# A change to a kernel

A Trainium2 kernel in raw Bass. Each change is traced through the code before it is run; then its result is given, and at the end why.

## The inputs

From the reference program:

~~~python
D_MODEL = 2048
BATCH = 1
SEQ = 256
DEPTH = 1
D_HGRN = D_MODEL // 2
HGRN_HEAD_DIM = 128
HGRN_HEADS = D_HGRN // HGRN_HEAD_DIM
D_CONV = D_MODEL - D_HGRN
D_MIX = D_HGRN + D_CONV
CONV_WIDTH = 3
CHUNK = 64
D_FF = -(-8 * D_MODEL // (3 * 256)) * 256
EPS = 1e-6
SPLIT_SIZES = (D_HGRN, D_HGRN, D_HGRN, D_HGRN, D_HGRN, D_CONV, D_CONV, D_CONV)
D_IN_PROJ = sum(SPLIT_SIZES)
SPLIT_OFFSETS = [int(o) for o in np.cumsum(SPLIT_SIZES)[:-1]]
N_HEADS_MLA = 8
Q_LORA_RANK = 512
KV_LORA_RANK = 512
QK_NOPE_DIM = 128
QK_ROPE_DIM = 64
QK_HEAD_DIM = QK_NOPE_DIM + QK_ROPE_DIM
V_HEAD_DIM = 128
MLA_WIDTH = N_HEADS_MLA * V_HEAD_DIM
N_HEADS_SB = 8
SB_HEAD_DIM = 128
SB_WIDTH = N_HEADS_SB * SB_HEAD_DIM
D_FF_2 = -(-8 * D_MODEL // (3 * 256)) * 256
D_IN = Q_LORA_RANK + KV_LORA_RANK + QK_ROPE_DIM + 3 * SB_WIDTH + 2 * D_MODEL
Q_BLOCK = 128
ROPE_THETA = 10000.0
_drawn_inputs = setup_inputs
def setup_inputs(seed=0):
    out = dict(first_inputs(seed))
    for name, value in second_inputs(seed + 1).items():
        if name != "x":
            out[name + "_2"] = value
    return out
def setup_inputs(seed=0):
    import zlib
    import numpy as np
    out = dict(_drawn_inputs(seed))
    spreads = {}
    factors = {'hgrn_norm_w': 6.934,
     'ffn_norm_w': 4.356,
     'final_norm_w': 2.677,
     'g_norm1_2': 7.138,
     'g_norm2_2': 4.209,
     'g_q_latent_2': 8.0,
     'g_kv_latent_2': 8.0,
     'g_q_head_2': 8.0,
     'g_k_head_2': 8.0}
    for name, (base, spread) in spreads.items():
        noise = np.random.default_rng([zlib.crc32(name.encode()), seed]).standard_normal(out[name].shape)
        drawn = base * np.exp(spread * noise) if base else spread * noise
        out[name] = __import__('jax').numpy.asarray(drawn.astype(out[name].dtype))
    for name, factor in factors.items():
        out[name] = (out[name] * factor).astype(out[name].dtype)
    return out
~~~

## The kernel

This version passes the check below. Parts that the changes do not touch are left out, as marked.

~~~python
from contextlib import ExitStack
import numpy as np
import concourse.bass as bass
from concourse import mybir
P = 128
S = 256
D = 2048
KT = D // P
EPS = 1e-6
BIG = -1.0e30
ALU = mybir.AluOpType
ACT = mybir.ActivationFunctionType
# ... lines 13 to 16 left out
RAW = 4
# ... lines 18 to 26 left out
KB = 1024
# ... lines 28 to 37 left out
class Tok:
# ... lines 39 to 43 left out
    def at(self):
        return self.queue.sem, self.queue.values[self.index]
class DmaTok:
# ... lines 47 to 51 left out
    def at(self):
        return self.sem, self.value
class Queue:
# ... lines 55 to 61 left out
    def do(self, fn, waits, cost=0.0, dma_sem=None):
        waits = list(waits) + self.held
# ... lines 64 to 78 left out
    def emit(self, eng):
        seen = {}
        for (fn, waits, dma_sem), counted in zip(self.ops, self.counted):
            for t in waits:
                sem, value = t.at()
# ... lines 84 to 94 left out
        self.t, self.r, self.free = t, r, []
# ... lines 96 to 98 left out
    def get(self, n=1):
        while len(self.items) < n:
            yield
        out = [self.items.pop(0) for _ in range(n)]
        return out[0] if n == 1 else out
    def put(self, slot, *toks):
        slot.free = list(toks)
# ... lines 106 to 110 left out
        self.tp = {}
# ... lines 112 to 115 left out
class Block:
    def __init__(self, tag, name, nb, groups, lhs, done, kts=None):
        self.tag, self.name, self.nb, self.groups = tag, name, nb, groups
        self.lhs, self.done = lhs, done
        self.kts = kts or [4 * g + i for g in groups for i in range(4)]
def two_block_kernel(nc, a, out, cut=None):
    ctx = ExitStack()
    with ctx:
# ... lines 124 to 128 left out
        def at(name, shape, dt, offset):
            assert offset + nbytes(shape) <= nc.sbuf_usable_end, (name, offset)
            return nc.alloc_sbuf_tensor_at(name, shape, dt, offset=offset)
# ... lines 132 to 135 left out
        def new(name, shape, dt=F32):
            return at(name, shape, dt, take(nbytes(shape)))
# ... lines 138 to 142 left out
        x = at("x", [P, 2, D], F32, x_at)
        hH = new("hH", [P, KT, S], F32R)
        hL = new("hL", [P, KT, S], F32R)
        ident = new("ident", [P, P])
# ... lines 147 to 154 left out
        adaF = new("adaF", [P, 96])
# ... lines 156 to 158 left out
        for i in range(NTMP):
            o = take(2 * KB)
            tmps.append(Slot(at(f"tmp{i}", [P, 512], F32, o), at(f"tmpr{i}", [P, 512], F32R, o)))
        tmp = Slots(tmps)
        ada_at = take(4 * KB)
        adacc = [at(f"adacc{i}", [P, 512], F32, ada_at + 2 * KB * i) for i in range(2)]
        arena = top[0]
        def ara(name, shape, dt=F32):
            return at(name, shape, dt, take(nbytes(shape)))
        mix_at = top[0]
        mH = ara("mH", [P, KT, S], F32R)
        mL = ara("mL", [P, KT, S], F32R)
        xT = at("xT", [P, KT, S], F32, mix_at)
        x0 = at("x0", [P, 2, D], F32, mix_at + 16 * KB)
        Qx = at("Qx", [P, 2, 1024], F32, x_at)
        Kx = at("Kx", [P, 2, 1024], F32, x_at + 8 * KB)
        qT = ara("qT", [P, 1024])
        TA = ara("TA", [P, 2048])
        TB = ara("TB", [P, 1024])
        ST = ara("ST", [P, 2, 4, P])
        sx_at = top[0]
        SX = ara("SX", [P, 2, 4, P])
        KC = at("KC", [P, 1024], F32, sx_at)
        Vv = ara("Vv", [P, 2, 512])
        Gg = ara("Gg", [P, 2, 512])
        U = ara("U", [P, 4, S + 2])
        msk = ara("msk", [P, 7, P], I32)
        top[0] = arena
        aH_at = top[0]
        aH = ara("aH", [P, 24, S], F32R)
        aL_at = top[0]
        aL = ara("aL", [P, 24, S], F32R)
        for t3, w, name in ((aH, whi, "xhi"), (aL, wlo, "xlo")):
            for i, kt in enumerate((20, 0, 4, 8)[:SPARE]):
                w.append(at(f"{name}{i}", [P, 2, 512], F32R, (aL_at if t3 is aL else aH_at) + kt * KB))
        fwB = ara("fwB", [P, D])
        gtB = ara("gtB", [P, D])
        top[0] = arena
        r1 = top[0]
        qn = ara("qn", [P, 8, S])
        kn = ara("kn", [P, 8, S])
        qr = ara("qr", [P, 8, S])
        kr = ara("kr", [P, 4, S])
        vm = ara("vm", [P, 2, 1024])
        yaH = at("yaH", [P, 8, S], F32R, r1)
        yaL = at("yaL", [P, 8, S], F32R, r1 + 8 * KB)
        ybH = at("ybH", [P, 8, S], F32R, r1 + 16 * KB)
        ybL = at("ybL", [P, 8, S], F32R, r1 + 24 * KB)
        ya_at = top[0]
        ya = ara("ya", [P, 8, S])
        r3 = top[0]
# ... lines 210 to 222 stand in the diff
        PE = Queue(sem("s_pe"))
        AC = Queue(sem("s_act"))
        VE = Queue(sem("s_dve"))
        PO = Queue(sem("s_pool"))
        SP = Queue(sem("s_sp"))
        def mm(o, lhsT, rhs, start, stop, waits=()):
            n = int(np.prod(o.shape[1:]))
            cost = n / 2390.0 if lhsT.dtype == F32R else max(4 * n / 2390.0, 0.218)
            return PE.do(lambda e: e.matmul(o, lhsT, rhs, start=start, stop=stop), waits, cost)
        def tr(o, i, waits=(), n=P):
            return PE.do(lambda e: e.transpose(o, i, ident[0:n, 0:n]), waits, 0.109)
        def act(o, i, func, waits=(), bias=0.0, scale=1.0, accum=None, n=512):
            cost = 0.1 + n * 8.4e-4 + (0.15 if accum is not None else 0.0)
            if accum is None:
                return AC.do(lambda e: e.activation(o, i, func, bias=bias, scale=scale), waits, cost)
            return AC.do(lambda e: e.activation(o, i, func, bias=bias, scale=scale, accum_out=accum), waits, cost)
        def acopy(o, i, waits=(), n=512):
            return AC.do(lambda e: e.copy(o, i), waits, 0.1 + n * 8.4e-4)
        def tt(o, p, q, op, waits=(), n=512):
            return VE.do(lambda e: e.tensor_tensor(o, p, q, op), waits, 0.08 + n * 1.05e-3)
        def stt(o, p, s, q, op0, op1, waits=(), n=512):
            return VE.do(lambda e: e.scalar_tensor_tensor(o, p, s, q, op0, op1), waits, 0.08 + n * 1.05e-3)
        def ts(o, p, s1, s2, op0, op1=None, waits=(), n=512):
            if op1 is None:
                return VE.do(lambda e: e.tensor_scalar(o, p, s1, None, op0), waits, 0.08 + n * 8e-4)
            return VE.do(lambda e: e.tensor_scalar(o, p, s1, s2, op0, op1), waits, 0.08 + n * 8e-4)
        def red(o, i, op, waits=(), n=512):
            return VE.do(lambda e: e.tensor_reduce(o, i, AX_X, op), waits, 0.08 + n * 1.05e-3)
        def recip(o, i, waits=()):
            return VE.do(lambda e: e.reciprocal(o, i), waits, 0.1)
        def vset(o, value, waits=()):
            return VE.do(lambda e: e.memset(o, value), waits, 0.1)
        def ppow(o, i, p, waits=()):
            return PO.do(lambda e: e.tensor_tensor(o, i, p, ALU.pow), waits, 0.35 + 0.17 * int(o.shape[-1]))
        def load(queue, o, i, s, value, waits=()):
            queue.do(lambda e: e.dma_start(o, i), waits, dma_sem=s)
            return DmaTok(s, value)
        def fence():
            return [Tok(q, len(q.ops) - 1, q.clock) for q in (PE, AC, VE, PO) if q.ops]
        def join(toks):
            for q in (PE, AC, VE, PO, SP):
# ... lines 264 to 297 left out
        VECS = load(AC, vec[:, :], a["vec"], sem("s_vec"), 16)
        s_late = sem("s_late")
        LATE = DmaTok(s_late, 64)
        s_ident = sem("s_ident")
        CONST = DmaTok(s_ident, 16)
        def load_late():
            load(SP, msk[:, :, :].rearrange("p a b -> p (a b)"), a["msk"], s_late, 0)
            load(SP, grope[:, :, :].rearrange("p a b -> p (a b)"), a["grope"].partition_broadcast(P), s_late, 0)
            load(SP, posi[:, :], a["pos"], s_late, 0)
            load(SP, freq[:, :], a["freq"].partition_broadcast(P), s_late, 0)
# ... lines 308 to 315 left out
        def sc(b, n=1):
            return stat[:, b:b + n]
# ... lines 318 to 321 left out
        def rsqrt(o, i, n, div, waits):
            t = ts(sc(i, n), sc(i, n), 1.0 / div, EPS, ALU.mult, ALU.add, waits, n=n)
# ... lines 324 to 326 left out
        def small_vectors():
# ... lines 328 to 333 left out
            T_LB.append(ts(sc(b_om, 16), sc(b_lb, 16), -1.0, 1.0, ALU.mult, ALU.add, [t], n=16))
# ... lines 335 to 339 left out
        after_unit = {}
        def issue():
            while len(unit_tok) < len(unit_src):
# ... lines 343 to 350 left out
                if u == 0:
                    for i in range(2):
                        sl = slice(512 * i, 512 * i + 512)
                        FIRST.append(load(SP, dst[:, sl], a[name][k][:, sl], sem(f"s_first{i}"), 16))
                    load_xT(1)
                    unit_tok.append(load(SP, dst[:, 1024:2048], a[name][k][:, 1024:2048], s_raw[0], 16))
                    load_xT(2)
                    continue
                unit_tok.append(load(SP, dst, a[name][k], s_raw[u % RAW], 16 * (u // RAW + 1), w))
                if u in after_unit:
                    after_unit[u]()
# ... lines 362 to 367 left out
        def ada_unit(j, g, u):
# ... lines 369 to 375 left out
            for k in range(4):
                src, ccol = raw[u % RAW][:, k, :], sc(b_c + 4 * g + k)
                if t is None:
                    t = ts(slot.t[:, :], src, ccol, None, ALU.mult, None, [unit_tok[u]] + T_C + slot.free)
                else:
                    t = stt(slot.t[:, :], src, ccol, slot.t[:, :], ALU.mult, ALU.add, [unit_tok[u], t])
# ... lines 382 to 387 left out
        def ada_sum(j, slot, t):
# ... lines 389 to 398 left out
            t1 = tt(v4(lo.t), v4(b.t), ident[:, :].unsqueeze(1).to_broadcast([P, 4, P]), ALU.mult, [tp, CONST])
            pst.put(b, t1)
            o = adaF[:, 4 * j:4 * j + 4]
            t2 = red(o, v4(lo.t), ALU.add, [t1])
            tmp.put(lo, t2)
            ada_ready[j] = tt(o, o, vc("b_ada", 4 * j, 4), ALU.add, [t2], n=4)
        def transposed(pieces, waits):
            yield from ripe(*waits)
            b = yield from pst.get()
            for k, src in enumerate(pieces):
                t = tr(b.t[:, P * k:P * k + P], src, list(waits) + [CONST] + b.free)
            return b, t
        def split_scaled(pieces, waits, n=S):
            for oh, _, src, scale in pieces:
                ta = act(oh, src, ACT.Copy, waits, scale=scale, n=n)
            for oh, ol, src, scale in pieces:
                t = stt(ol, src, scale, f(oh), ALU.mult, ALU.subtract, [ta], n=n)
            return t
        def split(oh, ol, src, waits, n=512):
            ta = acopy(oh, src, waits, n=n)
            return tt(ol, src, f(oh), ALU.subtract, [ta], n=n)
        def lhs_of(hi, lo, toks):
            return lambda kt, m: (hi[:, kt, :], lo[:, kt, :], toks.get((kt, m), toks.get(kt)))
# ... lines 422 to 425 left out
        XT_AT = (0, 2, 4, 8, 12, 16)
# ... lines 427 to 429 left out
        def load_xT(i):
            sl = slice(XT_AT[i], XT_AT[i + 1])
            t = load(SP, xT[:, sl, :], a["xT"][:, sl, :], s_x[i], 16)
            for kt in range(XT_AT[i], XT_AT[i + 1]):
                xT_tok[kt] = t
        X0 = []
        def load_x0(m):
            X0.append(load(SP, x0[:, m, :], a["x"][:, m, :], s_x0[m], 16))
        def stat_x0():
# ... lines 439 to 446 left out
            t = red(sc(b_r1, 2), sc(ssq, 8).rearrange("p (a b) -> p a b", a=2), ALU.add, [t], n=8)
            R1.append(rsqrt(b_r1, b_r1, 2, D, [t]))
        def prep_h1(k0, n=4):
            for kt in range(k0, k0 + n):
                h1Tok[kt] = split_scaled([(hH[:, kt, :], hL[:, kt, :], xT[:, kt, :], vc("attn_norm_w", kt))],
                                         [xT_tok[kt], VECS])
# ... lines 453 to 455 left out
        def evac_mix(kind, g):
            def go(acc, tp):
# ... lines 458 to 467 left out
                if kind in ("i", "gate"):
                    for m in range(2):
                        r = sc(b_r1 + m)
                        if kind == "i":
                            t = act(Vv[:, m, :], cs[m].t[:, :], ACT.Copy, w, scale=r)
                        else:
                            t = act(Gg[:, m, :], cs[m].t[:, :], ACT.Sigmoid, w, scale=r)
# ... lines 475 to 480 left out
                for m in range(2):
                    r, s = sc(b_r1 + m), ss[m]
                    if kind == "q":
                        t = act(s.t[:, :], cs[m].t[:, :], ACT.Sigmoid, [tp, R1[0]] + s.free, scale=r)
                        t = stt(s.t[:, :], cs[m].t[:, :], r, s.t[:, :], ALU.mult, ALU.mult, [t])
                    else:
                        t = act(s.t[:, :], cs[m].t[:, :], ACT.Copy, [tp, R1[0]] + s.free, scale=r)
                    acc.done(m, t)
                    toks.append(t)
                src, toks = toks, []
                for m in range(2):
                    b, t = yield from transposed([ss[m].t[:, P * k:P * k + P] for k in range(4)], [src[m]])
# ... lines 493 to 497 left out
                    elif kind in ("ff", "fb"):
                        z = int(kind == "ff")
                        act(tok_half(TA[:, 1024 * z:1024 * z + 1024], m), bv, ACT.Sigmoid, [t] + again)
                        t = act(tok_half(Kx[:, 1 - z, :], m), bv, ACT.Sigmoid, [], scale=-1.0)
# ... lines 502 to 506 left out
                    else:
# ... lines 508 to 512 left out
                        ty = split(mH[:, k:k + 4, P * m:P * m + P], mL[:, k:k + 4, P * m:P * m + P], v4(ys.t), [t])
                        tmp.put(ys, ty)
                        toks.append(ty)
                    pst.put(b, t)
                    toks.append(t)
                if kind in ("ff", "fb"):
                    z = int(kind == "ff")
                    yield
                    for hd in range(4):
                        col = (0 if z else 8) + 4 * g + hd
                        sl = slice(S * hd, S * hd + S)
                        o, k = TA[:, 1024 * z:1024 * z + 1024][:, sl], Kx[:, 1 - z, sl]
                        ts(o, o, sc(b_om + col), sc(b_lb + col), ALU.mult, ALU.add, [toks[-1]] + T_LB, n=S)
                        t = ts(k, k, sc(b_om + col), None, ALU.mult, None, [], n=S)
# ... lines 527 to 529 left out
                if kind == "b":
                    for kt in range(8 + 4 * g, 12 + 4 * g):
                        mixTok[kt] = toks[-2]
                G[kind] = toks
            return go
        def conv(g, toks):
            G = grp[g]
            G["y"] = {}
            for m in range(2):
                s = yield from tmp.get()
                ws = []
                for i in range(4):
                    kt = 4 * g + i
                    o = s.t[:, P * i:P * i + P]
                    sh = [U[:, i, P * m + d:P * m + d + P] for d in range(3)]
                    t = ts(o, sh[0], vc("conv_w", kt), None, ALU.mult, None, toks + T_U + s.free, n=P)
                    t = stt(o, sh[1], vc("conv_w", 8 + kt), o, ALU.mult, ALU.add, [t], n=P)
                    t = stt(o, sh[2], vc("conv_w", 16 + kt), o, ALU.mult, ALU.add, [t], n=P)
# ... lines 548 to 557 left out
        def hgrn(g):
# ... lines 559 to 569 left out
            upd.append(tt(KC[:, :], Kx[:, 0, :], Kx[:, 1, :], ALU.add, w + (G0["sx_free"] if g else []), n=1024))
# ... lines 571 to 636 left out
            if g == 1:
                X1.append(load(SP, x[:, :, :], a["x"], s_x1, 16, G["x_free"]))
# ... lines 639 to 646 left out
            for m in range(2):
                b = bs[m]
                for hd in range(4):
                    sl = slice(P * hd, P * hd + P)
                    mm(b.t[:, sl], ST[:, m, hd, :], Vv[:, m, sl], True, False,
                       [scores[0], scores[1]] + sx + G["i"] + b.free)
                    tp = mm(b.t[:, sl], SX[:, 1 - m, hd, :], Vv[:, 1 - m, sl], False, True)
                yield
                t = act(ss[m].t[:, :], b.t[:, :], ACT.Square, [tp] + ss[m].free)
                outs.append(red(sc(b_o + 4 * m, 4), v4(ss[m].t), ALU.add, [t]))
# ... lines 657 to 665 left out
            for p2 in range(2):
# ... lines 667 to 669 left out
                k0 = 4 * g + 2 * p2
                t = split_scaled([(mH[:, k0 + i, :], mL[:, k0 + i, :], b.t[:, S * i:S * i + S],
                                   vc("hgrn_norm_w", k0 + i)) for i in range(2)], [tp])
                pst.put(b, t)
                mixTok[k0] = mixTok[k0 + 1] = t
# ... lines 675 to 680 left out
        def resid1(j):
            def go(acc, tp):
                while not X1:
                    yield
                sl = slice(512 * j, 512 * j + 512)
                tv, ta = [], []
                for m in range(2):
                    c = acc.slots[m].t
                    tv.append(tt(x[:, m, sl], x[:, m, sl], c[:, :], ALU.add, [tp] + X1))
                    ta.append(act(c[:, :], x[:, m, sl], ACT.Square, [tv[m]], accum=sc(ssq + 4 * m + j)))
                    acc.done(m, ta[m])
                x_tok[j] = tv
                if j == 3:
                    t = red(sc(b_r2, 2), sc(ssq, 8).rearrange("p (a b) -> p a b", a=2), ALU.add, ta, n=8)
                    R2.append(rsqrt(b_r2, b_r2, 2, D, [t]))
                for p2 in range(2):
                    k0 = 4 * j + 2 * p2
                    b, tp = yield from transposed([x[:, m, P * kt:P * kt + P] for kt in (k0, k0 + 1)
# ... lines 699 to 701 left out
                    t = split_scaled([(hH[:, k0 + i, :], hL[:, k0 + i, :], b.t[:, S * i:S * i + S],
                                       vc("ffn_norm_w", k0 + i)) for i in range(2)], [tp])
                    pst.put(b, t)
                    h2Tok[k0] = h2Tok[k0 + 1] = t
            return go
        PARTS = ((0, 6), (6, 11))
        def ffn_blocks(tag, w_gu, w_dn, lhs, factor, first, last):
            blocks = []
            for part, (f0, f1) in enumerate(PARTS):
                toks, gates = {}, {}
                def gate(j, gates=gates):
                    def go(acc, tp):
# ... lines 714 to 717 left out
                        for m in range(2):
# ... lines 719 to 722 left out
                            else:
                                r = sc(b_r2 + m)
                                t = act(s.t[:, :], c[:, :], ACT.Sigmoid, [tp, factor[0]] + s.free, scale=r)
# ... lines 726 to 729 left out
                def up(j, gates=gates, toks=toks, f0=f0):
                    def go(acc, tp):
# ... lines 732 to 742 left out
                        k0 = 4 * (j - f0)
                        for m in range(2):
# ... lines 745 to 748 left out
                            sl = slice(P * m, P * m + P)
                            t = split(aH[:, k0:k0 + 4, sl], aL[:, k0:k0 + 4, sl], v4(b.t), [t])
                            pst.put(b, t)
                        for k in range(4):
                            toks[k0 + k] = t
                    return go
                for j in range(f0, f1):
                    blocks.append(Block(f"{tag}.gate{j}", w_gu, j, range(4), lhs, gate(j)))
                    blocks.append(Block(f"{tag}.up{j}", w_gu, 11 + j, range(4), lhs, up(j)))
                for j in range(4):
                    blocks.append(Block(f"{tag}.down{part}.{j}", w_dn, j, range(f0, f1), lhs_of(aH, aL, toks),
                                        (first, last)[part](j), list(range(4 * (f1 - f0)))))
            return blocks
        def add_x(j):
            def go(acc, tp):
                sl = slice(512 * j, 512 * j + 512)
                x_tok[j] = []
                for m in range(2):
                    t = tt(x[:, m, sl], x[:, m, sl], acc.slots[m].t[:, :], ALU.add, [tp])
# ... lines 768 to 778 left out
        def load_fw():
            FW.append(load(SP, fwB[:, :], a["final_norm_w"].partition_broadcast(P), s_fw, 16, fence()))
        def fin1(j):
            def go(acc, tp):
                sl = slice(512 * j, 512 * j + 512)
                tr3 = []
                for m in range(2):
# ... lines 786 to 788 left out
                    c, o = acc.slots[m].t, x[:, m, sl]
                    t = tt(s.t[:, :], o, c[:, :], ALU.add, [acc.tp[m]] + s.free)
                    ta = act(c[:, :], s.t[:, :], ACT.Square, [t], accum=sc(b_ss + 8 * m + j))
                    tv = tt(o, s.t[:, :], fwB[:, sl], ALU.mult, [t] + FW)
# ... lines 793 to 802 left out
                    t = red(sc(b_mm + 2 * m, 2), sc(b_ss + 8 * m, 8).rearrange("p (a b) -> p a b", a=2), ALU.add,
                            [tb], n=8)
                    t1 = ts(sc(b_r34 + m), S0, EPS / D, EPS * EPS, ALU.mult, ALU.add, [t], n=1)
                    t1 = stt(sc(b_r34 + m), S1, 1.0 / D, sc(b_r34 + m), ALU.mult, ALU.add, [t1], n=1)
                    t1 = ppow(sc(b_r34 + m), sc(b_r34 + m), sc(b_half), [t1, T_HALF])
                    t = ts(sc(b_r3 + m), S0, 1.0 / D, EPS, ALU.mult, ALU.add, [t], n=1)
                    tr3.append(ppow(sc(b_r3 + m), sc(b_r3 + m), sc(b_half), [t]))
                    if m == 0:
                        while not all(i in ada_ready for i in range(8)):
                            yield
                        tA = stt(sc(b_A1, 16), adaF[:, 16:32], 1.0, vc("g_norm1", 0, 16), ALU.add, ALU.mult,
                                 [ada_ready[i] for i in range(8)], n=16)
                        H = spread(b_r34, b_A1, 0, tA, h3Tok)
# ... lines 816 to 820 left out
                for i in range(4):
                    for m in range(2):
                        o = x[:, m, 512 * i:512 * i + 512]
                        X2.append(act(o, o, ACT.Copy, tr3 + H.state["rest"], scale=sc(b_r3 + m)))
                    yield
            return go
        class spread:
            def __init__(self, b_r, b_A, sh, tA, toks):
                self.b_r, self.b_A, self.sh, self.tA, self.toks = b_r, b_A, sh, tA, toks
                self.state = {}
                self.read = []
            def __call__(self, m, tr_):
                spawn(self.first(m, tr_), True)
            def scaled(self, s, m, j, tr_, by_act):
                o = x[:, m, 512 * j:512 * j + 512]
                if by_act:
                    t = act(s.t[:, :], o, ACT.Copy, [tr_] + s.free, scale=sc(self.b_r + m))
                else:
# ... lines 839 to 853 stand in the diff
                t2 = tt(lo, z, f(hi), ALU.subtract, [t1], n=2 * n)
                pst.put(b, t)
                tmp.put(aux, t2)
                for i in range(2):
                    for m in ms:
                        self.toks[k0 + i, m] = t2
                return tp
            def first(self, m, tr_):
                while m and 0 not in self.state:
                    yield
                ss = yield from tmp.get(2)
# ... lines 865 to 871 stand in the diff
                    while m == 0 and p >= FIRST_PIECES - 1 and (p >= FIRST_PIECES) + 1 > self.state.get("next", 0):
                        yield
                self.state[m] = tr_
                if m == 1:
                    spawn(self.rest(), True)
            def rest(self):
                while 0 not in self.state:
                    yield
                for j in range(2, 4):
                    ss = yield from tmp.get(2)
                    ty = [self.scaled(ss[m], m, j, self.state[m], m == 0) for m in range(2)]
                    for p in range(2):
                        tp = yield from self.piece(4 * j + 2 * p, (0, 1),
                                                   [ss[m].t[:, S * p + P * i:S * p + P * i + P] for i in range(2)
                                                    for m in range(2)], ty)
                        yield
                    for s in ss:
                        tmp.put(s, tp)
                self.state["rest"] = self.read
        ROPE = []
        def rope_tables():
# ... lines 893 to 903 left out
            for i, quarter in enumerate((0.0, 0.0, 0.25, 0.25)):
                z = slice(32 * i, 32 * i + 32)
                A, K = ang.t[:, z], k.t[:, z]
                t0 = ts(A, freq[:, :], sc(pf + i % 2), None, ALU.mult, None, [t, LATE] + ang.free + k.free, n=32)
                u = ts(K, A, float(1 / (2 * np.pi)), quarter, ALU.mult, ALU.add, [t0], n=32)
                u = ts(K, K, magic, None, ALU.add, None, [u], n=32)
                u = ts(K, K, -magic, -quarter, ALU.add, ALU.add, [u], n=32)
                for cc in (c1, c2, c3):
                    u = stt(A, K, -cc, A, ALU.mult, ALU.add, [u], n=32)
                us.append(ts(A, A, lim, -lim, ALU.min, ALU.max, [u], n=32))
# ... lines 914 to 919 left out
            for i, dst in enumerate((sind, cosd)):
                t = ts(dst[:, :, 0:32], dst[:, :, 32:64], (-1.0, 1.0)[i], None, ALU.mult, None, [u], n=64)
            ROPE.append(t)
        def rotate(o, src, aux, m, heads, waits):
            def bc(t):
                return t[:, m, :].unsqueeze(1).to_broadcast([P, heads, 64])
            def part(ap, i):
# ... lines 927 to 929 left out
            for i in range(2):
                sn = sind[:, m, 32 * i:32 * i + 32].unsqueeze(1).to_broadcast([P, heads, 32])
                ws.append(tt(part(aux, i), part(src, 1 - i), sn, ALU.mult, waits + ROPE, n=n // 2))
            t = tt(o, src, bc(cosd), ALU.mult, ws + waits, n=n)
            return tt(o, o, aux, ALU.add, ws + [t], n=n)
        cqTok, ckTok = {}, {}
        M = {}
        def latent(hi, lo, gname, toks):
            def go(acc, tp):
                ss = yield from tmp.get(2)
                b_i, b_r = cols(2), cols(2)
                src = []
# ... lines 942 to 948 left out
                for m in range(2):
                    src.append(act(ss[m].t[:, :], ss[m].t[:, :], ACT.Copy, [t], scale=sc(b_r + m)))
                for p2 in range(2):
                    b, tp = yield from transposed([ss[m].t[:, P * k:P * k + P] for k in (2 * p2, 2 * p2 + 1)
                                                   for m in range(2)], src)
                    yield
                    k0 = 2 * p2
                    t = split_scaled([(hi[:, k0 + i, :], lo[:, k0 + i, :], b.t[:, S * i:S * i + S],
                                       vc(gname, k0 + i)) for i in range(2)], [tp])
                    pst.put(b, t)
                    toks[k0] = toks[k0 + 1] = t
# ... lines 960 to 963 left out
        def evac_kpe(acc, tp):
# ... lines 965 to 977 left out
            src = s1.t[:, 0:P].rearrange("p (a b) -> p a b", a=2)
            t = tt(src, b.t[:, 0:P].rearrange("p (a b) -> p a b", a=2),
# ... lines 980 to 984 left out
            for m in range(2):
                ws.append(rotate(kpe[:, m:m + 1, :], src[:, m:m + 1, :],
# ... lines 987 to 991 left out
        def evac_qrope(acc, tp):
# ... lines 993 to 1001 left out
            for m in range(2):
                s, o = ss[m], ss[2 + m]
                t = act(o.t[:, :], s.t[:, :], ACT.Square, [tc[m]] + o.free)
                tss = red(sc(b_qss + 8 * m, 8), v8(o.t), ALU.add, [t])
# ... lines 1006 to 1008 left out
                aux = yield from tmp.get()
                t = rotate(v8(o.t), v8(s.t), v8(aux.t), m, 8, [t, tss] + aux.free)
                tmp.put(aux, t)
# ... lines 1012 to 1015 left out
        def evac_nope(which, n):
# ... lines 1017 to 1019 left out
            def go(acc, tp):
# ... lines 1021 to 1027 left out
                aux = yield from tmp.get()
                t = None
                for m in range(2):
                    t = act(aux.t[:, :], ss[m].t[:, :], ACT.Square, [tc[m]] + ([t] if t else aux.free))
                    t = red(sc(b_i + 4 * m, 4), v4(aux.t), ALU.add, [t])
                    tr_.append(t)
                    yield
                tmp.put(aux, t)
                src = []
                for m in range(2):
                    o = sc(b_i + 4 * m, 4)
                    if which == "q":
                        while "qrot" not in M:
                            yield
                        t = tt(o, o, sc(b_qss + 8 * m + 4 * n, 4), ALU.add, [tr_[m]] + M["qrot"][m][1], n=4)
                    else:
                        while "kpe" not in M:
                            yield
                        t = ts(o, o, sc(b_kss + m), None, ALU.add, None, [tr_[m]] + M["kpe"], n=4)
# ... lines 1047 to 1050 left out
                    src.append(t)
                    yield
                for m in range(2):
                    b, tp = yield from transposed([ss[m].t[:, P * k:P * k + P] for k in range(4)], [src[m]])
                    tmp.put(ss[m], tp)
                    yield
                    t = act(dst[:, 4 * n:4 * n + 4, P * m:P * m + P], v4(b.t), ACT.Copy, [tp], scale=gcol)
# ... lines 1058 to 1062 left out
        def rope_heads(which):
# ... lines 1064 to 1066 left out
            for m in range(2):
# ... lines 1068 to 1078 left out
                sl = slice(P * m, P * m + P)
                if which == "q":
                    o = qr[:, :, sl].rearrange("p (a two) t -> p a two t", two=2)
                    acopy(o[0:64, :, 0, :], v4(b.t)[0:64], [tp] + M["qr0"])
                    t = acopy(o[64:128, :, 1, :], v4(b.t)[64:128], [])
                else:
                    t = acopy(kr[:, :, sl], v4(b.t), [tp])
# ... lines 1086 to 1088 left out
        def evac_plain(dst, n, key):
            def go(acc, tp):
                for m in range(2):
                    t = acopy(dst[:, m, 512 * n:512 * n + 512], acc.slots[m].t[:, :], [tp])
                    acc.done(m, t)
                M[key, n] = [t]
                return
                yield
            return go
# ... lines 1098 to 1101 left out
        def values(tail, s, v, h, waits, n_slots):
# ... lines 1103 to 1108 left out
            sl = slice(P * h, P * h + P)
            mm(b.t[:, 0:S], v[:, 0, sl], s.t[:, 0:S], True, False, [t] + M[n_slots, h // 4] + b.free)
            tp = mm(b.t[:, P:S], v[:, 1, sl], s.t[:, S:384], False, True)
# ... lines 1112 to 1114 left out
        def mla_head(h):
# ... lines 1116 to 1127 left out
            t = stt(s.t[:, 0:384], b.t[:, 0:384], float(192.0 ** -0.5), amask[:, 0, :], ALU.mult, ALU.add,
# ... lines 1129 to 1132 left out
            t = ts(sc(mx, 2), sc(mx, 2), -1.0, None, ALU.mult, None, [t], n=2)
            yield
            act(s.t[:, 0:P], s.t[:, 0:P], ACT.Exp, [t], bias=sc(mx), accum=sc(sm), n=P)
            t = act(s.t[:, P:384], s.t[:, P:384], ACT.Exp, [], bias=sc(mx + 1), accum=sc(sm + 1), n=S)
            t = recip(sc(rc, 2), sc(sm, 2), [t])
            t1 = ts(s.t[:, 0:P], s.t[:, 0:P], sc(rc), None, ALU.mult, None, [t], n=P)
            t = ts(s.t[:, P:384], s.t[:, P:384], sc(rc + 1), None, ALU.mult, None, [t], n=S)
# ... lines 1140 to 1147 left out
        def ya_split():
# ... lines 1149 to 1151 left out
            for i in range(4):
                sl = slice(2 * i, 2 * i + 2)
                t = split(yaH[:, sl, :], yaL[:, sl, :], ya[:, sl, :], w + [y_tok["a", 2 * i + 1]])
# ... lines 1155 to 1158 left out
        def evac_heads(dst, n, key):
            def go(acc, tp):
                ss = yield from tmp.get(2)
                src = []
                for m in range(2):
                    t = acopy(ss[m].t[:, :], acc.slots[m].t[:, :], [tp] + ss[m].free)
                    acc.done(m, t)
                    src.append(t)
                for m in range(2):
                    b, tp = yield from transposed([ss[m].t[:, P * k:P * k + P] for k in range(4)], [src[m]])
# ... lines 1169 to 1174 left out
        def sb_head(h):
            n = h // 4
            while not (("qs", n) in M and ("ks", n) in M and ("vs", n) in M and "r1_free" in M):
# ... lines 1178 to 1184 left out
            t = stt(s.t[:, 0:384], b.t[:, 0:384], float(128.0 ** -0.5), amask[:, 1, :], ALU.mult, ALU.add,
                    [t] + s.free + AM, n=384)
            pst.put(b, t)
            tl = act(l.t[:, 0:384], s.t[:, 0:384], ACT.Sigmoid, [t] + l.free, scale=-1.0, n=384)
# ... lines 1189 to 1206 left out
            yield from values(tail, s, vs, h, [t], "vs")
        glTok = {}
        def evac_gl(i):
            def go(acc, tp):
# ... lines 1211 to 1225 left out
                for m in range(2):
                    t = acopy(gl[i][:, m, :], acc.slots[m].t[:, :], [tp] + w)
# ... lines 1228 to 1230 left out
        def gl_sigmoid():
            for i in range(8):
                while i not in glTok or len(sb_done) < 8:
                    yield
                o = gl[i][:, :, :].rearrange("p a b -> p (a b)")
# ... lines 1236 to 1240 left out
        def evac_mla(j):
            def go(acc, tp):
# ... lines 1243 to 1246 left out
                for m in range(2):
                    t = tt(ss[m].t[:, :], acc.slots[m].t[:, :], gl[j][:, m, :], ALU.mult,
# ... lines 1249 to 1252 left out
        def evac_sb(j):
            def go(acc, tp):
# ... lines 1255 to 1257 left out
                for m in range(2):
                    s, t = merge[j][m]
                    g = gl[4 + j][:, m, :]
                    t1 = tt(g, acc.slots[m].t[:, :], g, ALU.mult, [tp, glSig[j + 4]])
                    acc.done(m, t1)
                    tv.append(tt(s.t[:, :], s.t[:, :], g, ALU.add, [t, t1]))
                for m in range(2):
# ... lines 1265 to 1269 left out
                    sl = slice(P * m, P * m + P)
                    t = split(hH[:, 4 * j:4 * j + 4, sl], hL[:, 4 * j:4 * j + 4, sl], v4(b.t), [t])
# ... lines 1272 to 1279 left out
        def gate_tiles(part):
            for j in range(4):
                q = 4 * part + j
# ... lines 1283 to 1285 left out
                t = tt(v4(s.t), ident[:, :].unsqueeze(1).to_broadcast([P, 4, P]),
                       adaF[:, 4 * q:4 * q + 4].unsqueeze(2).to_broadcast([P, 4, P]), ALU.mult,
# ... lines 1288 to 1295 left out
                GT[part, j] = t
        h4Tok = {}
        b_r5 = cols(2)
        def gated_add(part, j, then=None):
            def go(acc, tp):
                while (part, j) not in GT:
                    yield
                sl = slice(512 * j, 512 * j + 512)
                for m in range(2):
# ... lines 1305 to 1307 left out
                    c, o = acc.slots[m].t, x[:, m, sl]
                    tc = tt(s.t[:, :], c[:, :], gtB[:, sl], ALU.mult, [acc.tp[m], GT[part, j]] + s.free)
                    t = tt(o, o, s.t[:, :], ALU.add, [tc] + X2)
                    tmp.put(s, t)
                    if part == 2:
# ... lines 1313 to 1324 left out
        def norm4(j, m, t):
            if j < 3:
                return
            t = red(sc(b_r5 + m), sc(b_ss + 8 * m, 4), ALU.add, [t], n=4)
            t = rsqrt(b_r5 + m, b_r5 + m, 1, D, [t])
            if m == 0:
                tA = stt(sc(b_A2, 16), adaF[:, 64:80], 1.0, vc("g_norm2", 0, 16), ALU.add, ALU.mult,
                         [ada_ready[i] for i in range(12, 20)], n=16)
                H2.append(spread(b_r5, b_A2, 48, tA, h4Tok))
# ... lines 1334 to 1336 left out
            H2[0](m, t)
        s_out = sem("s_out")
        n_out = [0]
        def store(j, m, t):
            sl = slice(512 * j, 512 * j + 512)
            load(SP, out[:, m, sl], x[:, m, sl], s_out, 0, [t])
            n_out[0] += 1
        blocks = []
        lhs1 = lhs_of(hH, hL, h1Tok)
        IN_AT = {"q": 0, "ff": 2, "fb": 4, "i": 6, "gate": 8, "b": 10, "c": 12, "h": 14}
        for g in range(2):
            for kind in ("q", "ff", "fb", "i", "gate", "c", "h", "b"):
                blocks.append(Block(f"in.{kind}{g}", "w_in", IN_AT[kind] + g, range(4), lhs1, evac_mix(kind, g)))
        lhsm = lhs_of(mH, mL, mixTok)
        for j in range(4):
            blocks.append(Block(f"out.{j}", "w_out", j, (0, 2, 1, 3), lhsm, resid1(j)))
        blocks += ffn_blocks("ffn", "w_gu", "w_down", lhs_of(hH, hL, h2Tok), R2, add_x, fin1)
        lhs3 = lhs_of(hH, hL, h3Tok)
# ... lines 1355 to 1364 stand in the diff
            blocks.append(Block(f"uv.{n}", "w_ukv", 2 + n, (0,), lck, evac_plain(vm, n, "vm")))
# ... lines 1366 to 1373 stand in the diff
        for j in range(4):
            blocks.append(Block(f"mla.{j}", "w_mla", j, range(2), lya, evac_mla(j)))
            blocks.append(Block(f"sb.{j}", "w_sb", j, range(2), lyb, evac_sb(j)))
        lme = lhs_of(hH, hL, meTok)
        for j in range(4):
            blocks.append(Block(f"out2.{j}", "w_out2", j, range(4), lme, gated_add(2, j, norm4)))
        blocks += ffn_blocks("ffn2", "w_gu2", "w_down2", lhs_of(hH, hL, h4Tok), None,
                             lambda j: gated_add(5, j), lambda j: gated_add(5, j, store))
        if cut:
            blocks = blocks[:1 + [b.tag for b in blocks].index(cut[0])]
        chunks = []
        ada_at_unit = {}
        ada_todo = [(j, g) for j in range(24) for g in range(4)]
        since = -4
# ... lines 1388 to 1393 stand in the diff
                halves = 1 if blk.name == "w_kpe" else 2
# ... lines 1395 to 1401 stand in the diff
                    ada_todo.pop(0)
                    since = 0
        if not cut:
            assert not ada_todo
        lo_t, pe_t = {}, {}
        buf, spare, freed = {}, {}, {}
        def split_chunk(c):
            blk, ci, u, hf = chunks[c]
            ensure(lambda: u < len(unit_tok), f"unit {u}")
            if c in spare:
                i, t = spare[c]
                w = [pe_t[t]]
            else:
                i = ring.pop(0)
                w = freed.get(i, [])
            buf[c] = i
            if c == 0:
                pieces = [(k, k + 1, FIRST[k]) for k in range(2)]
# ... lines 1420 to 1422 left out
            for k0, k1, t in pieces:
                src = raw[u % RAW][:, 2 * hf + k0:2 * hf + k1, :]
                n = 512 * (k1 - k0)
                th = acopy(whi[i][:, k0:k1, :], src, [t] + w, n=n)
                tl = tt(wlo[i][:, k0:k1, :], src, f(whi[i][:, k0:k1, :]), ALU.subtract, [th, t] + w, n=n)
                lo_t[c] += [tl] * (k1 - k0)
                if c == 0:
                    prep_h1(k0 + 1, 1)
            if hf == 1 or blk.name == "w_kpe":
# ... lines 1432 to 1440 left out
        def pe_visit(c, ms):
            blk, ci, u, hf = chunks[c]
            acc = accs[blocks.index(blk) % 2]
            if ci == 0 and ms[0] == 0:
                ensure(lambda: acc.ready, f"accumulators for {blk.tag}")
# ... lines 1446 to 1448 left out
            if blk.name == "w_kpe":
# ... lines 1450 to 1452 left out
                for kt in range(KT):
                    xh, xl, tok = blk.lhs(kt, 1)
                    mm(o, wh[:, kt, :], xh, kt == 0, False, [lo_t[c][0], tok] + acc.slots[0].free)
                    mm(o, wl[:, kt, :], xh, False, False)
                    t = mm(o, wh[:, kt, :], xl, False, kt == KT - 1)
                done_with(c, t)
                spawn(blk.done(acc, t), True)
                return
            for i in range(2):
                k = 2 * ci + i
                kt = blk.kts[k]
                for m in ms:
                    ensure(lambda: blk.lhs(kt, m)[2] is not None, f"{blk.tag} row tile {kt}")
                if i and len(ms) == 1:
                    run_tasks()
                for m in ms:
                    xh, xl, tok = blk.lhs(kt, m)
                    o, sl = acc.slots[m].t[:, :], slice(P * m, P * m + P)
                    mm(o, xh[:, sl], wh[:, i, :], k == 0, False, [lo_t[c][i], tok] + (acc.slots[m].free if k == 0 else []))
                    mm(o, xh[:, sl], wl[:, i, :], False, False)
                    t = mm(o, xl[:, sl], wh[:, i, :], False, k == len(blk.kts) - 1)
                    if k == len(blk.kts) - 1:
                        acc.tp[m] = t
            if ms[-1] == 1:
                done_with(c, t)
            if k == len(blk.kts) - 1 and ms[0] == 0:
                spawn(blk.done(acc, t), True)
        def start_of(tag):
            for c, (blk, ci, u, hf) in enumerate(chunks):
                if blk.tag == tag and ci == 0:
# ... lines 1483 to 1491 left out
        when("ffn.gate0", lambda: F0.append(fence()), 4)
        when("ffn.gate0", lambda: join(F0[0]), 8)
        when("ffn.gate1", load_fw)
        when("ffn.gate8", lambda: spawn(rope_tables()))
# ... lines 1496 to 1498 left out
        def attention_memory():
            w = fence()
            M["qr0"] = [PO.do(lambda e: e.memset(qr[:, :, :], 0.0), w)]
            AM.append(load(SP, amask[:, :, :].rearrange("p a b -> p (a b)"), a["amask"], s_am, 16, w))
            M["att0"] = w
        when("c_q", attention_memory, SKEW)
        when("c_q", lambda: join(M["att0"]), SKEW + 2)
        for h in range(8):
            when("uq.0", lambda h=h: spawn(mla_head(h)))
        when("uq.0", lambda: spawn(ya_split()))
        for h in range(8):
            when("ks.0", lambda h=h: spawn(sb_head(h)))
        when("gl.0", lambda: spawn(gl_sigmoid()))
        when("ffn2.gate0", lambda: F1.append(fence()), 4)
        when("ffn2.gate0", lambda: join(F1[0]), 8)
        when("in.q0", small_vectors, 4)
        when("in.q0", lambda: spawn(stat_x0(), True), 8)
# ... lines 1516 to 1524 stand in the diff
        starts = [n for n in (start_of("c_q"), start_of("ffn2.gate0")) if n > 0]
        early = {}
        for n in starts:
            for i, after in enumerate((n - 11, n - 9, n - 7, n - 5)[:SPARE]):
                spare[n + i] = HL + i, after
                early[n - SKEW - AHEAD + i] = n + i
        for n in starts + [len(chunks) + 1000]:
            while c < min(n - SKEW, len(chunks)):
                visits.append((c, (0, 1), [c + AHEAD, early.get(c, c + AHEAD)]))
                c += 1
            if c < len(chunks):
                for i in range(SKEW):
                    visits.append((c + i, (0,), [n - 1, early.get(c + i, n - 1)]))
                for i in range(SKEW):
                    visits.append((c + i, (1,), []))
                for i in range(SKEW):
                    visits.append((n + i, (0,), []))
# ... lines 1542 to 1548 left out
        for c, ms, ds in visits:
# ... lines 1550 to 1554 left out
            pe_visit(c, ms)
            if ms[-1] == 1:
# ... lines 1557 to 1566 left out
        for q in (PE, AC, VE, PO, SP):
            q.count()
        with nc.Block() as block:
# ... lines 1570 to 1582 left out
            def _(e):
                SP.emit(e)
                e.wait_ge(s_out, 16 * n_out[0])
NBLOCKS = {"w_in": 16, "w_out": 4, "w_gu": 22, "w_down": 4, "w_ada": 24, "w_in2a": 2, "w_in2b": 14, "w_kpe": 1,
# ... lines 1587 to 1603 left out
def layout(inputs):
# ... lines 1605 to 1625 left out
    amask = np.concatenate([np.where(t[None, :] <= t[:, None], 0, BIG), none,
# ... lines 1627 to 1630 left out
    return {
# ... lines 1632 to 1637 left out
        "ident": np.eye(P, dtype=np.float32),
        "msk": msk,
        "amask": amask,
# ... lines 1641 to 1648 left out
        "w_in2b": units(w2[:, 1088:]),
# ... lines 1650 to 1657 left out
~~~

## The check

Each version is built for the chip and then run in the instruction-level simulator with its race detector on. The run must end, and the outputs must be finite and agree with the reference within bounds. A version can fail by a data race, a semaphore race, a deadlock, NaN or inf, wrong values, a read of memory that it has not written, or a refusal by the build. The simulator fills memory that was never written with NaN and refuses most reads of bytes that still belong to an earlier tile.

## Change 1, to the kernel above

~~~diff
--- before.py
+++ after.py
@@ -210,13 +210,13 @@
         qs = ara("qs", [P, 8, S])
         ks = ara("ks", [P, 8, S])
         vs = ara("vs", [P, 2, 1024])
+        amask = ara("amask", [P, 2, 384])
         gl_at = [r1 + 32 * KB, ya_at, ya_at + 4 * KB] + [r3 + 4 * KB * i for i in range(5)]
         gl = [at(f"gl{i}", [P, 2, 512], F32, o) for i, o in enumerate(gl_at)]
         cqH = at("cqH", [P, 4, S], F32R, r3)
         cqL = at("cqL", [P, 4, S], F32R, r3 + 4 * KB)
         ckH = at("ckH", [P, 4, S], F32R, r3 + 8 * KB)
         ckL = at("ckL", [P, 4, S], F32R, r3 + 12 * KB)
-        amask = at("amask", [P, 2, 384], F32, ada_at)
         banks = [ctx.enter_context(nc.psum_tensor(f"bank{i}", [P, 512], F32)) for i in range(8)]
         accs = [Acc([Slot(banks[2 * i]), Slot(banks[2 * i + 1])]) for i in range(2)]
         pst = Slots([Slot(b) for b in banks[4:]])
@@ -839,15 +839,19 @@
                     t = ts(s.t[:, :], o, sc(self.b_r + m), None, ALU.mult, None, [tr_] + s.free)
                 self.read.append(t)
                 return t
-            def piece(self, k0, ms, src, waits):
+            def piece(self, k0, ms, src, waits, by_act=True):
                 b, tp = yield from transposed(src, waits)
                 aux = yield from tmp.get()
                 n = P * len(ms)
                 tl = slice(P * ms[0], P * ms[0] + n)
                 for i in range(2):
                     kt, sl = k0 + i, slice(n * i, n * i + n)
-                    t = act(aux.t[:, sl], b.t[:, sl], ACT.Identity, [tp, self.tA] + aux.free,
-                            bias=adaF[:, self.sh + kt:self.sh + kt + 1], scale=sc(self.b_A + kt), n=n + 100)
+                    shift, w = adaF[:, self.sh + kt:self.sh + kt + 1], [tp, self.tA] + aux.free
+                    if by_act:
+                        t = act(aux.t[:, sl], b.t[:, sl], ACT.Identity, w, bias=shift, scale=sc(self.b_A + kt),
+                                n=n + 100)
+                    else:
+                        t = ts(aux.t[:, sl], b.t[:, sl], sc(self.b_A + kt), shift, ALU.mult, ALU.add, w, n=n)
                 z = aux.t[:, 0:2 * n].rearrange("p (a b) -> p a b", a=2)
                 hi, lo = hH[:, k0:k0 + 2, tl], hL[:, k0:k0 + 2, tl]
                 t1 = VE.do(lambda e: e.tensor_copy(hi, z), [t], 0.08 + 2 * n * 5.2e-4)
@@ -865,7 +869,8 @@
                 ty = [self.scaled(ss[0], m, 0, tr_, False), self.scaled(ss[1], m, 1, tr_, True)]
                 for p in range(4):
                     y, o = ss[p // 2], S * (p % 2)
-                    tp = yield from self.piece(2 * p, (m,), [y.t[:, o:o + P], y.t[:, o + P:o + S]], [ty[p // 2]])
+                    tp = yield from self.piece(2 * p, (m,), [y.t[:, o:o + P], y.t[:, o + P:o + S]], [ty[p // 2]],
+                                               p != 2 if m == 0 else p % 2 == 0)
                     if p % 2:
                         tmp.put(y, tp)
                     self.state["first", m] = p
@@ -1355,10 +1360,13 @@
         blocks.append(Block("c_q", "w_in2a", 0, range(4), lhs3, latent(cqH, cqL, "g_q_latent", cqTok)))
         blocks.append(Block("c_kv", "w_in2a", 1, range(4), lhs3, latent(ckH, ckL, "g_kv_latent", ckTok)))
         blocks.append(Block("k_pe", "w_kpe", 0, (0,), lhs3, evac_kpe, list(range(KT))))
+        vs_blocks = [Block(f"vs.{n}", "w_in2b", 4 + n, range(4), lhs3, evac_plain(vs, n, "vs")) for n in range(2)]
+        blocks.append(vs_blocks[0])
         lcq, lck = lhs_of(cqH, cqL, cqTok), lhs_of(ckH, ckL, ckTok)
         blocks.append(Block("uq.rope", "w_uq", 0, (0,), lcq, evac_qrope))
         for n in range(2):
             blocks.append(Block(f"uq.{n}", "w_uq", 1 + n, (0,), lcq, evac_nope("q", n)))
+        blocks.append(vs_blocks[1])
         for n in range(2):
             blocks.append(Block(f"uk.{n}", "w_ukv", n, (0,), lck, evac_nope("k", n)))
         for n in range(2):
@@ -1366,8 +1374,6 @@
         for i, (dst, key) in enumerate(((qs, "qs"), (ks, "ks"))):
             for n in range(2):
                 blocks.append(Block(f"{key}.{n}", "w_in2b", 2 * i + n, range(4), lhs3, evac_heads(dst, n, key)))
-        for n in range(2):
-            blocks.append(Block(f"vs.{n}", "w_in2b", 4 + n, range(4), lhs3, evac_plain(vs, n, "vs")))
         for i in range(8):
             blocks.append(Block(f"gl.{i}", "w_in2b", 6 + i, range(4), lhs3, evac_gl(i)))
         lya, lyb = lhs_of(yaH, yaL, yaTok), lhs_of(ybH, ybL, ybTok)
@@ -1388,6 +1394,8 @@
         for bi, blk in enumerate(blocks):
             ng = a[blk.name].shape[0] // NBLOCKS[blk.name]
             part = blk.tag.split(".")[0]
+            if blk.tag in ("gl.0", "ffn2.gate0"):
+                since = -4
             for gi, g in enumerate(blk.groups):
                 u = len(unit_src)
                 unit_src.append((blk.name, blk.nb * ng + g))
@@ -1395,7 +1403,9 @@
                 for hf in range(halves):
                     chunks.append((blk, 2 * gi + hf, u, hf))
                 since += 1
-                every = {"in": 5, "out": 4, "ffn": 2, "ffn2": 3}.get(part)
+                every = {"in": 5, "out": 4, "ffn": 2, "gl": 4, "ffn2": 3}.get(part)
+                if blk.tag in ("ffn.down1.2", "ffn.down1.3"):
+                    every = None
                 if every and since >= every and ada_todo and (ada_todo[0][0] < 20 or part == "ffn2"):
                     ada_at_unit[u] = (len(unit_src),) + ada_todo[0]
                     unit_src.append(("w_ada", 4 * ada_todo[0][0] + ada_todo[0][1]))
@@ -1516,9 +1526,8 @@
         load_xT(0)
         after_unit[1] = lambda: load_xT(3)
         after_unit[2] = lambda: load_xT(4)
-        after_unit[4] = lambda: load(SP, ident[:, :], a["ident"], s_ident, 16)
-        after_unit[5] = lambda: load_x0(0)
-        after_unit[7] = lambda: load_x0(1)
+        after_unit[4] = lambda: load_x0(0)
+        after_unit[6] = lambda: (load_x0(1), load(SP, ident[:, :], a["ident"], s_ident, 16))
         after_unit[9] = load_late
         issue()
         visits, c = [], 0
~~~

### Trace

1. Hunks in order.
(a) `amask` leaves `ada_at` (the `adacc` bytes) for an arena allocation after `vs`.
(b) `piece` gains `by_act`; when it is false, a VectorE `tensor_scalar` reads the PSUM bank in place of the activation.
(c) `first` passes `p != 2 if m == 0 else p % 2 == 0`.
(d) Block `vs.0` moves to just after `k_pe`, and `vs.1` to just after `uq.1`; the old loop goes.
(e) `since = -4` at `gl.0` and `ffn2.gate0`; `gl` may take ada units every 4; `ffn.down1.2` and `ffn.down1.3` take none.
(f) The SP order of `x0(0)`, `x0(1)` and `ident` changes (`s_x0`, `s_ident`).

2. Space for (a), counted from `arena`. First layout: `mH` 16, `mL` 16, `qT` 4, `TA` 8, `TB` 4, `ST` 4, `SX` 4, `Vv` 4, `Gg` 4 KiB, which is 64 KiB or 65536 B. `U` is 4*258*4 = 4128 B (4160 B as `take` rounds it up to a multiple of 64) and `msk` 7*128*4 = 3584 B, so the end is 73280 B. Third layout: 8+8+8+4+8 = 36, `ya` 44, `qs`, `ks`, `vs` 68 KiB, plus 2*384*4 = 3072 B, so the end is 72704 B. The third layout stays below the first, so `at`'s assert has nothing new to refuse.

3. Who shares bytes 69632..72704? `U`'s last 32 B and `msk`. Both belong to the hgrn phase. In the second layout `aH` and `aL` end at 48 KiB, `fwB` at 56 and `gtB` at 64, so none reaches 68. The load carries `w = fence()`, the last operations of PE, AC, VE and PO at `c_q`, long after hgrn; the printed `stt` for `sb_head` waits on `AM`. The `mla_head` waits are on left-out lines; the diff does not alter them. The new place has no later tenant.

4. Does (a) leave a stale user at `ada_at`? Only `adacc` remains there. That matters for (e), where an accumulation may stay open across attention; with `amask` gone nothing printed overwrites it.

5. The VectorE branch in (b): `ts(aux.t[:, sl], b.t[:, sl], sc(self.b_A + kt), shift, ALU.mult, ALU.add, w, n=n)`. One tensor input comes from PSUM, the scalars are two fp32 [P,1] SBUF operands, and the output is fp32 SBUF. The Trainium skill's PSUM page allows VectorE reads, and its VectorE page asks that two pointer scalars share a dtype; they do. The formula, in*scale + bias, equals the Identity activation.

6. Are the scalars ready? `w` holds `self.tA`. For the first spread `tA` waits `ada_ready[i] for i in range(8)`, which covers `adaF` 0:32: shift 0:16 and scale 16:32. For the second, `range(12, 20)` covers 48:80: shift 48:64 and scale 64:80. Both operands are covered by `tA`. Same-engine read-after-write is not left to issue order, since `tA` is an explicit wait.

7. The rest of `piece` with the branch. `by_act` is one value for both `i`, so `t` is the later of two operations on one engine. `t1` waits `[t]`, `t2` waits `t1`; `pst.put(b, t)` gives the next PE user the VectorE token. Does the WAR on `hH` survive? Formerly VE saw `tp` through ACT; now it waits `tp` itself. No two engines read the bank within one piece, and the reading engine waits `tp` after PE's transposes, so the collision rule has no unordered pair here.

8. The selector in (c): m=0 gives p=0,1,3 ACT and p=2 VE; m=1 gives p=0,2 ACT and p=1,3 VE. Piece 2p covers kt 0..7 as before. `rest` uses the default. `self.read` is filled in `scaled`, untouched.

9. Bytes of (d). `r3` is at 44 KiB: `cqH` 44, `cqL` 48, `ckH` 52, `ckL` 56..60. `vs` is 60..68, so writing it early does not touch the latents still being read by `uq` and `uk`. Earlier tenants `Gg` and `U` died in hgrn; `gtB` (56..64) is not written until gate part 2. `evac_plain` waits only `[tp]`, but `when("c_q", lambda: join(M["att0"]), SKEW + 2)` comes before it.

10. Order for (d). `nb` is still 4+n, so the weights are the same. `lhs3` is valid until the merge writes `hH`. `values` waits `M[n_slots, h // 4]`, and `sb_head` polls `("vs", n) in M`; both are satisfied sooner. Accumulators alternate by block index; the waits `acc.ready` and `slots[m].free` follow the new index. `evac_plain` takes neither tmp nor pst slots, so no new slot cycle arises from it.

11. Count for (e), since `assert not ada_todo` is a builder check. "in": 64 units, start -4, first at 9, then every 5 up to 64, which gives 12. "out": 16 units, every 4, gives 4; total 16. "ffn": 88 + 24 + 20 = 132 units, less 10 for the excluded blocks, so 122/2 = 61; total 77. Left: 19.

12. `gl`: since=-4, 32 units; firings after units 8, 12 and 16 take (19,1), (19,2), (19,3). Then the head is (20,0) and `< 20` stops it at 80. `ffn2`: since=-4, first after 7 units, then every 3; the sixteenth falls after 7+45 = 52 of 132. All 96 are placed and the assert holds.

13. Are the late ones in time? `norm4` indexes `ada_ready[i]` directly to 19, with a build-time KeyError if absent. j=19 finishes its units halfway through `gl`, before 16 more gl units, `mla`, `sb` and `out2`; `ada_sum` has many task turns. Gate part 5 needs j 20..23: j=20 ends at ffn2 unit 16, j=23 at 52. `gated_add(5, j)` starts after unit 54 with a poll on `GT`, and down0.3 ends at 72. The spread at `fin1` needs only j 0..7.

14. Can `ada_sum` in `gl` deadlock over tmp and pst with the `sb_head` tasks? The acquisition lines of both are left out. One sum is involved, and its printed end returns both slots, `pst.put(b, t1)` and `tmp.put(lo, t2)`. Nothing printed shows a cycle.

15. (f): `ident` now follows unit 6 and `x0(1)`. Unit 6 reuses raw[2], so it needs the splits of unit 2, which depend on matmuls preceding any transpose. The q0 evacuation needs `R1`, hence `x0(1)`, before its transposes anyway; and `x0(1)` moved earlier, from unit 7 to 6. Every transpose waits `CONST`, which is value 16 of a single DMA on `s_ident`. No wait loop forms.

16. Weighing. No fault was found. The riskiest access is the ada accumulation resumed during `gl` in `adacc`, closed by `amask = ara("amask", [P, 2, 384])`; next is the VectorE PSUM read, closed by `[tp, self.tA] + aux.free`. The residual risk lies in the left-out slot handling of `ada_sum`. The forecast is a pass.

Verdict before the run: it passes the check (chance of passing: 88 in 100).

### Result

The version passed the check.

## Why change 1 passed

A near version read memory that it had not written, or went out of bounds:

~~~text
RuntimeError: Attempt to read data for sbuf tensor adacc1_91 (id: 48) accessed memory that's potentially conflicting with
  - amask_145 (line 131, 
~~~

From that version to this one:

~~~diff
--- before.py
+++ after.py
@@ -211,4 +211,5 @@
         ks = ara("ks", [P, 8, S])
         vs = ara("vs", [P, 2, 1024])
+        amask = ara("amask", [P, 2, 384])
         gl_at = [r1 + 32 * KB, ya_at, ya_at + 4 * KB] + [r3 + 4 * KB * i for i in range(5)]
         gl = [at(f"gl{i}", [P, 2, 512], F32, o) for i, o in enumerate(gl_at)]
@@ -217,5 +218,4 @@
         ckH = at("ckH", [P, 4, S], F32R, r3 + 8 * KB)
         ckL = at("ckL", [P, 4, S], F32R, r3 + 12 * KB)
-        amask = at("amask", [P, 2, 384], F32, ada_at)
         banks = [ctx.enter_context(nc.psum_tensor(f"bank{i}", [P, 512], F32)) for i in range(8)]
         accs = [Acc([Slot(banks[2 * i]), Slot(banks[2 * i + 1])]) for i in range(2)]
~~~

The easiest break is bytes shared between the ada accumulators and `amask`. The near version keeps `amask = at("amask", [P, 2, 384], F32, ada_at)`, which is 3072 B over all 2048 B of `adacc0` and the first 1024 B of `adacc1`.

Before the change that was safe by count: 12 units in "in", 4 in "out", and room for 66 in "ffn", so all 80 units with j below 20 were done before `attention_memory` loaded `amask` at `c_q`. Excluding `ffn.down1.2` and `ffn.down1.3` leaves 12 + 4 + 61 = 77. Unit (19,0) is then summed in "ffn", while (19,1) to (19,3) resume in "gl", after the load. The partial sum must survive attention.

The near run's message says this: a read of `adacc1` meets memory conflicting with `amask`. The code that picks the accumulator is left out, but the odd j = 19 fits the name.

`amask = ara("amask", [P, 2, 384])` puts the mask at arena bytes 69632 to 72704. There it meets only `U`'s last 32 B and `msk`, both used in the hgrn phase, and its load waits `fence()`. The deciding rule comes from the code and the message: an open accumulator's bytes may not be lent out.

The trace in hindsight. The forecast was right. Steps 4, 11 and 12 decided it: only the accumulators remain at `ada_at`, 77 units are placed before attention, and (19,1) to (19,3) run in "gl". Recounted: 12 + 4 + 61 = 77, firings after gl units 8, 12 and 16, and the sixteenth ffn2 firing at 7 + 45 = 52. The 73280 and 72704 B ends also hold. Step 4 said only that a sum "may stay open"; the counts make that certain for j = 19. Step 14 rested on left-out slot lines, and step 3 partly on left-out `mla_head` waits; the pass settles both for the simulator. The VectorE read of PSUM on a chip is not run.

To carry over. When a change moves part of an accumulation past another phase, recount which partial sums are open across that phase and check whether any buffer is laid over the accumulator's bytes there.
